# A change to a kernel

A Trainium2 kernel in Tile for eight cores. Each change is traced through the code before it is run; then its result is given, and at the end why.

## The inputs

From the reference program:

~~~python
D_MODEL = 1024
BATCH = 1
SEQ = 512
DEPTH = 2
GRID_W = 64
CTX_LEN = 256
N_MIXERS = 2
N_ATTN_LAYERS = (DEPTH + N_MIXERS - 1) // N_MIXERS
N_RET_LAYERS = DEPTH // N_MIXERS
HEAD_DIM = 64
N_HEADS = D_MODEL // HEAD_DIM
N_KV_HEADS = N_HEADS // 4
GQA_GROUP = N_HEADS // N_KV_HEADS
WINDOW = 128
ATTN_BLOCK = 128
ATTN_PROJ = (N_HEADS + 2 * N_KV_HEADS) * HEAD_DIM
RET_HEADS = D_MODEL // 256
RET_QK_DIM = D_MODEL // RET_HEADS
RET_V_DIM = 2 * D_MODEL // RET_HEADS
RET_VWIDTH = 2 * D_MODEL
RET_CHUNK = 128
RET_PROJ = 2 * D_MODEL + 2 * RET_VWIDTH
D_FF = -(-8 * D_MODEL // (3 * 256)) * 256
ROPE_BASE = 10000.0
EPS = 1e-6
NEG_INF = -1e30
kernel_name = 'hybrid_swa_sink_retention_dit'
_drawn_inputs = setup_float32
def setup_float32(seed: int = 0) -> dict:
    key = jax.random.key(0)
    ks = jax.random.split(key, 19)
    f32 = jnp.float32
    def nrm(k, shape, scale):
        return jax.random.normal(k, shape, f32) * scale
    gamma = 1.0 - 2.0 ** (-5.0 - np.arange(RET_HEADS))
    decay_init = jnp.asarray(np.log(gamma / (1.0 - gamma)), dtype=f32)
    return {
        'x': nrm(ks[0], (BATCH, SEQ, D_MODEL), 1.0),
        'c': nrm(ks[1], (BATCH, D_MODEL), 1.0),
        'ctx': nrm(ks[2], (BATCH, CTX_LEN, D_MODEL), 1.0),
        'c_ctx': nrm(ks[3], (D_MODEL,), 1.0),
        'ada_w': nrm(ks[4], (DEPTH, D_MODEL, 6 * D_MODEL), 0.5 * D_MODEL ** -0.5),
        'ada_b': nrm(ks[5], (DEPTH, 6 * D_MODEL), 0.02),
        'norm1_g': 1.0 + nrm(ks[6], (DEPTH, D_MODEL), 0.02),
        'norm2_g': 1.0 + nrm(ks[7], (DEPTH, D_MODEL), 0.02),
        'ffn_w_in': nrm(ks[8], (DEPTH, D_MODEL, 2 * D_FF), D_MODEL ** -0.5),
        'ffn_w_out': nrm(ks[9], (DEPTH, D_FF, D_MODEL), D_FF ** -0.5),
        'attn_w_qkv': nrm(ks[10], (N_ATTN_LAYERS, D_MODEL, ATTN_PROJ), D_MODEL ** -0.5),
        'attn_q_norm': 1.0 + nrm(ks[11], (N_ATTN_LAYERS, HEAD_DIM), 0.02),
        'attn_k_norm': 1.0 + nrm(ks[12], (N_ATTN_LAYERS, HEAD_DIM), 0.02),
        'attn_sink': nrm(ks[13], (N_ATTN_LAYERS, N_HEADS), 0.5),
        'attn_w_o': nrm(ks[14], (N_ATTN_LAYERS, N_HEADS * HEAD_DIM, D_MODEL), (N_HEADS * HEAD_DIM) ** -0.5),
        'ret_w_qkvg': nrm(ks[15], (N_RET_LAYERS, D_MODEL, RET_PROJ), D_MODEL ** -0.5),
        'ret_decay_logit': decay_init[None, None, :] + nrm(ks[16], (N_RET_LAYERS, 2, RET_HEADS), 0.01),
        'ret_gn_g': 1.0 + nrm(ks[17], (N_RET_LAYERS, RET_VWIDTH), 0.02),
        'ret_w_o': nrm(ks[18], (N_RET_LAYERS, RET_VWIDTH, D_MODEL), RET_VWIDTH ** -0.5),
    }
def setup_float32(seed=0):
    import zlib
    import numpy as np
    out = dict(_drawn_inputs(seed))
    spreads = {}
    factors = {'norm1_g': 7.681,
     'norm2_g': 6.412,
     'attn_q_norm': 8.0,
     'attn_k_norm': 8.0,
     'attn_sink': 8.0,
     'ret_gn_g': 8.0}
    for name, (base, spread) in spreads.items():
        noise = np.random.default_rng([zlib.crc32(name.encode()), seed]).standard_normal(out[name].shape)
        drawn = base * np.exp(spread * noise) if base else spread * noise
        out[name] = jnp.asarray(drawn.astype(out[name].dtype))
    for name, factor in factors.items():
        out[name] = (out[name] * factor).astype(out[name].dtype)
    return out
def setup_inputs():
    return {k: jnp.asarray(v).astype(jnp.bfloat16) for k, v in setup_float32(0).items()}
~~~

## The kernel

This version passes the check below. Parts that the changes do not touch are left out, as marked.

~~~python
import math
import numpy as np
import ml_dtypes
import concourse.bass as bass
from concourse import mybir
BF = mybir.dt.bfloat16
F32 = mybir.dt.float32
I32 = mybir.dt.int32
FR = mybir.dt.float32r
ALU = mybir.AluOpType
AF = mybir.ActivationFunctionType
AX = mybir.AxisListType
G8 = [list(range(8))]
EPS = 1e-6
NEG = -1e30
def input_shard_spec():
    return {"ffn_w_out": (None, ("core_a", "core_b", "hbm"), None)}
def _rope_consts():
    inv16 = 10000.0 ** (-np.arange(0, 32, 2, dtype=np.float64) / 32)
    n = np.arange(512)
    row, col = n // 64, n % 64
    ar, ac = row[:, None] * inv16, col[:, None] * inv16
    cos = np.concatenate([np.cos(ar), np.cos(ar), np.cos(ac), np.cos(ac)], 1)
    sin = np.concatenate([-np.sin(ar), np.sin(ar), -np.sin(ac), np.sin(ac)], 1)
    cos = cos.reshape(4, 128, 64).transpose(1, 0, 2).reshape(128, 256)
    sin = sin.reshape(4, 128, 64).transpose(1, 0, 2).reshape(128, 256)
    return np.concatenate([cos, sin], 1).astype(np.float32)
def _rope_ret_consts():
    inv64 = 10000.0 ** (-np.arange(0, 128, 2, dtype=np.float64) / 128)
    f = np.concatenate([inv64, inv64])[:, None]
    n = np.arange(512)
    ang = np.stack([f * (n // 64)[None, :], f * (n % 64)[None, :]], 1)
    t = np.stack([np.cos(ang), np.sin(ang)], 1)
    t = t.reshape(128, 2, 2, 2, 256).transpose(0, 3, 1, 2, 4)
    return t.reshape(128, 2048).astype(ml_dtypes.bfloat16)
def _mat_consts():
    i = np.arange(128)
    ident = np.eye(128)
    rot = np.zeros((128, 128))
    for m in range(64):
        rot[m + 64, m] = -1.0
        rot[m, m + 64] = 1.0
    prev = np.where(i[None, :] >= i[:, None], 0.0, NEG)
    nxt = np.where(i[None, :] <= i[:, None], 0.0, NEG)
    ones = np.ones((128, 128))
    return np.concatenate([ident, rot, prev, nxt, ones], 1).astype(ml_dtypes.bfloat16)
def kernel(tc, ins, outs):
    nc = tc.nc
    sp, act, dve, pool_e, pe = nc.sync, nc.scalar, nc.vector, nc.gpsimd, nc.tensor
    pid = sp.partition_id()
    pkv = sp.snap(pid // 2)
    const_mat = nc.inline_tensor(_mat_consts(), name="const_mat")
    const_rope = nc.inline_tensor(_rope_consts(), name="const_rope")
    const_rret = nc.inline_tensor(_rope_ret_consts(), name="const_rret")
    K = 1024
    with tc.sbuf_pool(name="cst", bufs=1) as cst, tc.sbuf_pool(name="mem", bufs=1) as mem, tc.psum_pool(name="ps", bufs=8) as ps:
        def bank(shape, dt=F32, name="bk"):
            return ps.tile(shape, dt, name=name, tag="bk", bufs=5)
        def chain(shape, dt=F32, name="ch"):
            return ps.tile(shape, dt, name=name, tag="ch", bufs=3)
        def at(off, shape, dt, name):
            return mem.tile(shape, dt, name=name, offset=int(off * K))
        def bcol(ap, n):
            return ap.unsqueeze(2).to_broadcast([ap.shape[0], ap.shape[1], n])
        def gate(tile_ap, src_ap):
            pool_e.tensor_copy(tile_ap, src_ap)
        xt = at(73, [128, 6, 1024], BF, "xt")
        sp.dma_start(out=xt[:, 4:6, :], in_=ins["ctx"][0, :, :].rearrange("(t p) d -> p t d", p=128))
        vb = cst.tile([48, 128], BF, name="vb")
        act.dma_start(out=vb[0:8, :], in_=ins["c"][0, :].rearrange("(k p) -> k p", p=128))
        act.dma_start(out=vb[8:16, :], in_=ins["c_ctx"][:].rearrange("(k p) -> k p", p=128))
        cm = cst.tile([128, 5, 128], BF, name="cm")
# ... lines 73 to 75 left out
        sp.dma_start(out=ada_a[:], in_=ins["ada_w"][0, :, bass.ds(pid * 256, 256)].rearrange("(k p) f -> p k f", p=128))
        dlog = cst.tile([128, 2], BF, name="dlog")
# ... lines 78 to 81 left out
        sp.dma_start(out=wqkv[:, :, 0:128], in_=wq_src[:, bass.ds(pid * 128, 128)].rearrange("(k p) f -> p k f", p=128))
        for c0, src0 in ((128, 1024), (192, 1280)):
            sp.dma_start(out=wqkv[:, :, c0:c0 + 64], in_=wq_src[:, bass.ds(src0 + pkv * 64, 64)].rearrange("(k p) f -> p k f", p=128))
        NU = 1408
        V = at(33, [128, NU], F32, "V")
        pool_e.iota(V[:], pattern=[[1, NU]], base=-640, channel_multiplier=-1, allow_small_or_imprecise_dtypes=True)
        va = cst.tile([96, 128], BF, name="va")
# ... lines 89 to 91 left out
        gq = cst.tile([128, 2, 64], BF, name="gq")
        pool_e.dma_start(out=gq[:, 0, :], in_=ins["attn_q_norm"][0:1, :].to_broadcast([128, 64]))
        pool_e.dma_start(out=gq[:, 1, :], in_=ins["attn_k_norm"][0:1, :].to_broadcast([128, 64]))
        sc16 = cst.tile([128, 1], F32, name="sc16")
        dve.memset(sc16[:], -math.log(16.0))
        negm = cst.tile([128, 128], BF, name="negm")
        dve.memset(negm[:], -1.0 / 512)
        epsc = cst.tile([128, 1], F32, name="epsc")
        dve.memset(epsc[:], EPS)
        def rstd_act(out, in_, n):
            act.activation(out, in_, AF.Sqrt, bias=epsc[:], scale=1.0 / n)
            dve.reciprocal(out, out)
        def rstd(out, in_, n, name, iters):
            shp = list(out.shape)
            v = cst.tile(shp, F32, name=name + "v", tag=name + "v")
            t = cst.tile(shp, F32, name=name + "t", tag=name + "t")
            dve.tensor_scalar(v[:], in_, 1.0 / n, EPS, ALU.mult, ALU.add)
            dve.tensor_scalar(out.bitcast(I32), v[:].bitcast(I32), -0.5, float(0x5f3759df), ALU.mult, ALU.add)
            for _ in range(iters):
                dve.tensor_tensor(t[:], out, out, ALU.mult)
                dve.scalar_tensor_tensor(t[:], t[:], -0.5, v[:], ALU.mult, ALU.mult)
                dve.scalar_tensor_tensor(out, t[:], 1.5, out, ALU.add, ALU.mult)
        manual = tc.manual_schedule(engines={mybir.EngineType.PE, mybir.EngineType.Activation, mybir.EngineType.DVE})
        manual.__enter__()
        dmy = cst.tile([128, 1], F32, name="dmy")
        act.activation(dmy[:], sc16[:], AF.Exp)
        cvec = cst.tile([128, 50], F32, name="cvec")
        cact = cst.tile([128, 8, 4], BF, name="cact")
        cf = cst.tile([128, 2, 8], F32, name="cf")
        bvec = cst.tile([128, 96], F32, name="bvec")
        identf = cst.tile([128, 128], F32, name="identf")
# ... lines 123 to 125 left out
        gf = cst.tile([128, 3, 64], F32, name="gf")
        gsw = cst.tile([128, 3, 64], F32, name="gsw")
        def gemv_mm(w, nblk, p, b0):
            for b in range(nblk):
                for k in range(8):
                    pe.matmul(p[:, b0 + b, :], lhsT=w[:, k, b * 128:(b + 1) * 128], rhs=cact[:, k, :], start=(k == 0), stop=(k == 7))
        def gemv_out(p, nblk, name):
            s = cst.tile([128, nblk, 2], F32, name=name)
            dve.tensor_copy(s[:], p[:, :, 0:2])
            dve.tensor_tensor(s[:], s[:], p[:, :, 2:4], ALU.add)
            r = cst.tile([128, 8, nblk, 2], F32, name=name + "g")
            return s, r
        def xchg(pairs, kind, stream):
            with tc.collective(replica_groups=G8, shared_outs=[o for o, _, _ in pairs], sems=len(pairs), stream=stream) as cc:
                incs = [cc.remote_dma_broadcast_einops(o, i, remote_sem=cc.sems[n], **{("repeat" if kind == "ag" else "rearrange"): pat}) for n, (o, i, pat) in enumerate(pairs)]
                for n, (o, i, pat) in enumerate(pairs):
                    cc.wait_inc(cc.sems[n], incs[n], acquire=[o])
        Fd = at(161, [128, 1152], F32, "Fd")
        Bd = at(165.5, [128, 1152], F32, "Bd")
        pv = chain([128, 16], BF)
        pe.transpose(pv[:], vb[0:16, :], ident[0:16, 0:16])
        act.activation(cf[:], pv[:].rearrange("p (s k) -> p s k", s=2), AF.Tanh, scale=0.5)
        dve.tensor_scalar(cf[:], cf[:], 0.5, 0.5, ALU.mult, ALU.add)
        dve.tensor_tensor(cf[:], cf[:], pv[:].rearrange("p (s k) -> p s k", s=2), ALU.mult)
# ... lines 150 to 153 left out
        ss0 = cst.tile([128, 6], F32, name="ss0")
        rs0 = cst.tile([128, 6], F32, name="rs0")
# ... lines 156 to 160 left out
        m0a = cst.tile([128, 16, 2], F32, name="m0a")
        A0 = cst.tile([128, 8, 2], F32, name="A0")
        Bb = cst.tile([128, 8, 2], BF, name="Bb")
        def x_transpose(g):
            if g not in xps:
                xps[g] = [bank([128, 4, 256], BF) for _ in range(2)]
            for k in range(8):
                for t in range(2):
                    pe.transpose(xps[g][k // 4][:, k % 4, t * 128:(t + 1) * 128], xt[:, 2 * g + t, k * 128:(k + 1) * 128], ident)
        def x_scale(g):
            for k in (0, 4, 1, 5, 2, 6, 3, 7):
                src, dst, a = xps[g][k // 4][:, k % 4, :], xT[:, k, 256 * g:256 * g + 256], A0[:, k, g // 2:g // 2 + 1]
                if k < 4:
                    dve.tensor_scalar_mul(dst, src, a)
                else:
                    act.activation(dst, src, AF.Copy, scale=a)
        def x_square(t, eng):
            if eng == "act":
                act.activation(junk[:], xt[:, t, :], AF.Square, accum_out=ss0[:, t:t + 1])
            else:
                dve.scalar_tensor_tensor(junk2[:], xt[:, t, :], 1.0, xt[:, t, :], ALU.mult, ALU.mult, accum_out=ss0[:, t:t + 1])
        def qkv(g):
            p = qkv_ps[g]
            for n, k in enumerate((0, 4, 1, 5, 2, 6, 3, 7)):
                for t in range(2):
                    c0 = 256 * g + t * 128
                    pe.matmul(p[:, t, :], lhsT=xT[:, k, c0:c0 + 128], rhs=Wf[:, k, :], start=(n == 0 and t == 0), stop=(n == 7), skip_group_check=True)
        def qkv_bias(s_):
            p = chain([128, 256])
            for k in range(8):
                pe.matmul(p[:], lhsT=Bb[:, k, s_:s_ + 1].to_broadcast([128, 128]), rhs=wqkv[:, k, :], start=(k == 0), stop=(k == 7))
            act.copy(bias0[:, s_, :], p[:])
        QT = at(65, [65, 2, 768], FR, "QT")
        KT = at(85, [65, 768], FR, "KT")
# ... lines 195 to 198 left out
        def qk_a(g):
            o = 121 + 10 * ((g + 1) % 3)
            qp = at(o, [128, 2, 256], F32, f"qp{g}")
            for t in range(2):
                dve.scalar_tensor_tensor(qp[:, t, :], qkv_ps[g][:, t, :], rs0[:, 2 * g + t:2 * g + t + 1], bias0[:, g // 2, :], ALU.mult, ALU.add)
            sq = at(o + 2, [128, 2, 192], F32, f"sq{g}")
            act.activation(sq[:], qp[:, :, 0:192], AF.Square)
            pool_e.tensor_copy(vaug[:, 2 * g:2 * g + 2, 0:64], qp[:, :, 192:256])
            st[g] = qp, sq, o
        def qk_n(g):
            qp, sq, o = st[g]
            s6 = cst.tile([128, 6], F32, name=f"s6{g}")
            r6 = cst.tile([128, 6], F32, name=f"r6{g}")
            dve.reduce_sum(s6[:], sq[:].rearrange("p t (h d) -> p (t h) d", h=3), AX.X)
            rstd_act(r6[:], s6[:], 64)
            st[g] = qp, r6, o
        def qk_f(g):
            qp, r6, o = st[g]
            qf = at(o + 3.5, [128, 2, 3, 64], F32, f"qf{g}")
            dve.tensor_tensor(qf[:], qp[:, :, 0:192].rearrange("p t (h d) -> p t h d", h=3), r6[:].rearrange("p (t h) -> p t h", t=2).unsqueeze(3).to_broadcast([128, 2, 3, 64]), ALU.mult)
            qr = at(o + 8, [128, 2, 3, 64], F32, f"qr{g}")
            if g == 2:
                dve.tensor_tensor(qr[:].rearrange("p t h d -> p t (h d)"), qf[:].rearrange("p t h d -> p t (h d)"), gf[:].rearrange("p h d -> p (h d)").unsqueeze(1).to_broadcast([128, 2, 192]), ALU.mult)
                st[g] = qr, None, None
                return
            sl = slice(2 * g, 2 * g + 2)
            t1 = at(o + 5, [128, 2, 3, 64], F32, f"t1{g}")
            t2 = at(o + 6.5, [128, 2, 3, 64], F32, f"t2{g}")
            pool_e.tensor_tensor(t1[:].rearrange("p t h d -> p (t h d)"), qf[:].rearrange("p t h d -> p (t h d)"), cosg[:, sl, :, :].rearrange("p t h d -> p (t h d)"), ALU.mult)
            v = lambda a: a.rearrange("p t h (a z e) -> p (t h a) z e", a=2, z=2)
            for z in range(2):
                dve.tensor_tensor(v(t2[:])[:, :, z, :], v(qf[:])[:, :, 1 - z, :], v(sing[:, sl, :, :])[:, :, z, :], ALU.mult)
            st[g] = qr, t1, t2
        def qk_t(g):
            qr, t1, t2 = st[g]
            if g != 2:
                dve.tensor_tensor(qr[:], t1[:], t2[:], ALU.add)
            tp = chain([64, 2, 256])
            tk = chain([64, 256])
            for h in (2, 0, 1):
                for t in range(2):
                    dst = tk[:, t * 128:(t + 1) * 128] if h == 2 else tp[:, h, t * 128:(t + 1) * 128]
                    pe.transpose(dst, qr[:, t, h, :], identf[:])
            act.copy(KT[0:64, 256 * g:256 * g + 256], tk[:])
            act.copy(QT[0:64, :, 256 * g:256 * g + 256], tp[:])
        sink8 = cst.tile([128, 2], F32, name="sink8")
        sinkf = cst.tile([128, 2], F32, name="sinkf")
        mx = cst.tile([128, 6, 2, 3], F32, name="mx")
        nm = cst.tile([128, 6, 2], F32, name="nm")
        nmb = cst.tile([128, 6, 2], BF, name="nmb")
        es = cst.tile([128, 6, 2], F32, name="es")
        osend = [cst.tile([128, 8, 32], BF, name=f"osend{g}") for g in range(3)]
        orecv = [cst.tile([128, 8, 32], BF, name=f"orecv{g}") for g in range(3)]
        def neigh(j):
            return [b for b in (j - 1, j, j + 1) if 0 <= b < 4] if j < 4 else []
        def att_max(j):
            loc = neigh(j)
            qcol = slice(j * 128, j * 128 + 128)
            sc = bank([128, 2, 256])
            for h in range(2):
                pe.matmul(sc[:, h, :], lhsT=QT[0:64, h, qcol], rhs=KT[0:64, 512:768], start=True, stop=True)
            dve.reduce_max(mx[:, j, :, 1], sc[:], AX.X)
            if loc:
                for h in range(2):
                    s_ = bank([128, 384])
                    n = len(loc) * 128
                    pe.matmul(s_[:, 0:n], lhsT=QT[0:64, h, qcol], rhs=KT[0:64, loc[0] * 128:loc[0] * 128 + n], start=True, stop=True)
                    for i, b in enumerate(loc):
                        if b != j:
                            pe.matmul(s_[:, i * 128:i * 128 + 128], lhsT=ident, rhs=mprev if b < j else mnext, start=False, stop=True, skip_group_check=True)
                    dve.reduce_max(mx[:, j, h, 2:3], s_[:, 0:n], AX.X)
            dve.reduce_max(nm[:, j, :], mx[:, j, :, :], AX.X)
            dve.tensor_scalar_mul(nmb[:, j, :], nm[:, j, :], -1.0)
            dve.scalar_tensor_tensor(nm[:, j, :], nmb[:, j, :], 0.125, sinkf[:], ALU.mult, ALU.add)
        def att_row(j):
            mr = chain([1, 2, 128])
            for h in range(2):
                pe.matmul(mr[:, h, :], lhsT=nmb[:, j, h:h + 1], rhs=ident, start=True, stop=True)
            act.copy(QT[64:65, :, 128 * j:128 * j + 128], mr[:])
            act.activation(es[:, j, :], nm[:, j, :], AF.Exp)
        PTs, ots = {}, {}
        def blocks_of(j):
            return [(4, None), (5, None)] + [(b, None if b == j else (mnext if b < j else mprev)) for b in neigh(j)]
        def att_exp(j):
            qcol = slice(j * 128, j * 128 + 128)
            blocks = blocks_of(j)
            PTs[j] = PT = at(73 + 2.5 * (j % 4), [128, 5, 2, 128], BF, f"PT{j}")
            for i0 in range(0, len(blocks), 2):
                grp = blocks[i0:i0 + 2]
                sb = bank([128, 2, 2, 128])
                for i, (b, m) in enumerate(grp):
                    pe.matmul(sb[:, i, :, :], lhsT=KT[0:65, b * 128:b * 128 + 128], rhs=QT[0:65, :, qcol], start=True, stop=True)
                    if m is not None:
                        for h in range(2):
                            pe.matmul(sb[:, i, h, :], lhsT=ident, rhs=m, start=False, stop=True, skip_group_check=True)
                act.activation(PT[:, i0:i0 + len(grp), :, :], sb[:, 0:len(grp), :, :], AF.Exp, scale=0.125)
        def att_pv(j):
            blocks, PT = blocks_of(j), PTs[j]
            po = chain([128, 2, 65])
            for h in range(2):
                for i, (b, m) in enumerate(blocks):
                    pe.matmul(po[:, h, :], lhsT=PT[:, i, h, :], rhs=vaug[:, b, :], start=(i == 0), stop=(i == len(blocks) - 1))
            den = cst.tile([128, 2], F32, name=f"den{j}")
            dve.tensor_tensor(den[:], po[:, :, 64], es[:, j, :], ALU.add)
            dve.reciprocal(den[:], den[:])
            ots[j] = ot = cst.tile([128, 2, 64], BF, name=f"ot{j}")
            dve.tensor_tensor(ot[:], po[:, :, 0:64], bcol(den[:], 64), ALU.mult)
        def att_out(j):
            g, i_ = j // 2, j % 2
            pt2 = chain([128, 128], BF)
            pe.transpose(pt2[:], ots[j][:].rearrange("p h d -> p (h d)"), ident)
            act.copy(osend[g][:, 4 * i_:4 * i_ + 4, :], pt2[:].rearrange("p (s t) -> p s t", s=4))
        def o_send(g):
            xchg([(orecv[g][:], osend[g][:], "R p S t -> S p R t")], "a2a", f"g{g}")
        xr = [cst.tile([128, 8, 32], F32, name=f"xr{g}") for g in range(3)]
        hxs = {}
        def residual(p, gv, g):
            tmp = cst.tile([128, 8, 32], F32, name=f"rt{g}", tag=f"rt{g}")
            dve.tensor_tensor(tmp[:], p, bcol(gv, 32), ALU.mult)
            dve.tensor_tensor(xr[g][:], xr[g][:], tmp[:], ALU.add)
        def norm_a(A, g):
            sq = cst.tile([128, 8, 32], BF, name=f"nsq{g}", tag=f"nsq{g}")
            act.activation(sq[:], xr[g][:], AF.Square)
            xa = cst.tile([128, 8, 32], F32, name=f"nxa{g}", tag=f"rt{g}")
            dve.tensor_tensor(xa[:], xr[g][:], bcol(A, 32), ALU.mult)
            return sq, xa
        def norm_b(sx, B, g, with_act=False):
            sq, xa = sx
            p = chain([128, 32])
            for k in range(8):
                pe.matmul(p[:], lhsT=ones, rhs=sq[:, k, :], start=(k == 0), stop=(k == 7))
            r = cst.tile([128, 32], F32, name=f"nr{g}", tag=f"nr{g}")
            if with_act:
                rstd_act(r[:], p[:], 1024)
            else:
                rstd(r[:], p[:], 1024, f"n{g}", 2)
            dve.tensor_tensor(xa[:], xa[:], r[:, None, :].to_broadcast([128, 8, 32]), ALU.mult)
            h = cst.tile([128, 8, 32], BF, name=f"nh{g}", tag=f"nh{g}")
            dve.tensor_tensor(h[:], xa[:], bcol(B, 32), ALU.add)
            hx = at(98 + 4 * g, [128, 8, 256], BF, f"hx{g}")
            xchg([(hx[:].rearrange("p k (r t) -> p k r t", r=8), h[:], "R p k t -> S p k R t")], "ag", f"g{g}")
            hxs[g] = hx
        KS = ((0, 128), (128, 128), (256, 96))
        fas, snds, rcvs = {}, {}, {}
        def ffn_gu(g, win, i):
            o, w = KS[i]
            hx = hxs[g]
            if i == 0:
                fas[g] = at(134 + 1.5 * g, [128, 3, 256], BF, f"fa{g}")
            pg = bank([128, 2, 256])
            for u in range(2):
                for k in range(8):
                    pe.matmul(pg[0:w, u, :], lhsT=win[:, k, 352 * u + o:352 * u + o + w], rhs=hx[:, k, :], start=(k == 0), stop=(k == 7))
            sg = cst.tile([128, 256], BF, name="sg", tag="sg", bufs=3)
            act.activation(sg[0:w, :], pg[0:w, 0, :], AF.Silu)
            dve.tensor_tensor(fas[g][0:w, i, :], pg[0:w, 1, :], sg[0:w, :], ALU.mult)
        def ffn_out(g, wout, q):
            f0 = 2 * q
            if q == 0:
                snds[g] = at(110 + 4 * g, [128, 8, 8, 32], BF, f"snd{g}")
            p = bank([128, 2, 256])
            for f in range(2):
                c0 = (f0 + f) * 128
                for i, (o, w) in enumerate(KS):
                    pe.matmul(p[:, f, :], lhsT=wout[0:w, i, c0:c0 + 128], rhs=fas[g][0:w, i, :], start=(i == 0), stop=(i == 2))
            dst = snds[g][:, :, f0:f0 + 2, :].rearrange("p s f t -> p f s t")
            src = p[:].rearrange("p f (s t) -> p f s t", s=8)
            (act.copy if q % 2 == 0 else dve.tensor_copy)(dst, src)
            if q == 3:
                rcvs[g] = at(122 + 4 * g, [128, 8, 8, 32], BF, f"rcv{g}")
                xchg([(rcvs[g][:].rearrange("p r f t -> p r (f t)"), snds[g][:].rearrange("p s f t -> p s (f t)"), "R p S f -> S p R f")], "a2a", f"g{g}")
        def ffn_sum(g):
            p = chain([128, 8, 32])
            for r in range(8):
                pe.matmul(p[:], lhsT=ident, rhs=rcvs[g][:, r, :, :], start=(r == 0), stop=(r == 7))
            return p[:]
        def load_win(l, off, name, after, us=(0, 1), w=None):
            w = at(off, [128, 8, 704], BF, name) if w is None else w
            for u in us:
                gate(w[0:1, 0, 352 * u:352 * u + 1], after)
                sp.dma_start(out=w[:, :, 352 * u:352 * u + 352], in_=ins["ffn_w_in"][l, :, bass.ds(2816 * u + pid * 352, 352)].rearrange("(k p) f -> p k f", p=128))
            return w
        def load_wout(l, off, name, after):
            w = at(off, [128, 3, 1024], BF, name)
            gate(w[0:1, 0, 0:1], after)
            gate(w[0:1, 2, 0:1], after)
            sp.dma_start(out=w[:, 0:2, :], in_=ins["ffn_w_out"][l, 0:256, :].rearrange("(k p) f -> p k f", p=128))
            sp.dma_start(out=w[0:96, 2, :], in_=ins["ffn_w_out"][l, 256:352, :])
            return w
        dve.tensor_scalar(Fd[:], V[:, 256:1408], 0.0, None, ALU.max)
        dve.tensor_scalar(Bd[:], V[:, 0:1152], 0.0, None, ALU.min)
        def warm(tile_ap, n):
            for _ in range(n):
                pe.matmul(tile_ap, lhsT=ident, rhs=cm[:, 0:4, :], start=True, stop=True)
        def warm_bank(n):
            w_ = bank([128, 512], name="warm")
            warm(w_[:], n)
# ... lines 396 to 398 left out
        lg = cst.tile([128, 2], F32, name="lg")
        nlb = cst.tile([128, 1], F32, name="nlb")
        la = cst.tile([128, 2], F32, name="la")
        dve.tensor_scalar(la[:], dlog[:], -1.0, None, ALU.mult)
        dve.tensor_tensor(la[:], la[:], dlog[:], ALU.max)
        act.activation(la[:], la[:], AF.Exp, scale=-1.0)
        act.activation(la[:], la[:], AF.Ln, bias=1.0)
        pga = chain([128, 2, 4])
        gemv_mm(ada_a, 2, pga, 0)
        qkv_ps[2] = chain([128, 2, 256], name="qkvps2")
        warm(qkv_ps[2][:], 4)
        ms_a, mg_a = gemv_out(pga, 2, "ms_a")
        xchg([(mg_a[:], ms_a[:], "R p b s -> S p R b s")], "ag", None)
        one = ms_a[0:1, 0, 0:1]
        gate(xt[0:1, 0, 0:1], one)
        sp.dma_start(out=xt[:, 0:2, :], in_=ins["x"][0, 0:256, :].rearrange("(t p) d -> p t d", p=128))
        gate(xt[0:1, 2, 0:1], one)
        sp.dma_start(out=xt[:, 2:4, :], in_=ins["x"][0, 256:512, :].rearrange("(t p) d -> p t d", p=128))
        rope = cst.tile([128, 512], F32, name="rope")
        gate(rope[0:1, 0:1], one)
        sp.dma_start(out=rope[:], in_=const_rope[:, :])
        sinkb = cst.tile([128, 2], BF, name="sinkb")
        gate(sinkb[0:1, 0:1], one)
        sp.dma_start(out=sinkb[:], in_=ins["attn_sink"][0:1, bass.ds(pid * 2, 2)].to_broadcast([128, 2]))
        pool_e.tensor_copy(Wf[:, :, 128:256], wqkv[:, :, 128:256])
        ada_b = at(99, [128, 8, 512], BF, "ada_b")
        ada_l1 = at(107, [128, 8, 768], BF, "ada_l1")
        gate(ada_b[0:1, 0, 0:1], one)
        gate(ada_l1[0:1, 0, 0:1], one)
        sp.dma_start(out=ada_b[:], in_=ins["ada_w"][0, :, bass.ds(2048 + pid * 512, 512)].rearrange("(k p) f -> p k f", p=128))
        sp.dma_start(out=ada_l1[:], in_=ins["ada_w"][1, :, bass.ds(pid * 768, 768)].rearrange("(k p) f -> p k f", p=128))
        xown = at(119, [96, 1024], BF, "xown")
        gate(xown[0:1, 0:1], one)
        gate(xown[32:33, 0:1], ms_a[32:33, 0, 0:1])
        gate(xown[64:65, 0:1], ms_a[64:65, 0, 0:1])
        sp.dma_start(out=xown[0:32, :], in_=ins["x"][0, bass.ds(pid * 32, 32), :])
        sp.dma_start(out=xown[32:64, :], in_=ins["x"][0, bass.ds(256 + pid * 32, 32), :])
        sp.dma_start(out=xown[64:96, :], in_=ins["ctx"][0, bass.ds(pid * 32, 32), :])
        vg = cst.tile([2, 128], BF, name="vg")
        gate(vg[0:1, 0:1], one)
        sp.dma_start(out=vg[:], in_=ins["ret_gn_g"][0, bass.ds(pid * 256, 256)].rearrange("(k p) -> k p", p=128))
        pb = chain([128, 96], BF)
        pe.transpose(pb[:], va[:], ident[0:96, 0:96])
        dve.tensor_copy(bvec[:], pb[:])
        pv2 = chain([128, 48], BF)
        pe.transpose(pv2[:], vb[0:48, :], ident[0:48, 0:48])
        dve.tensor_copy(cvec[:, 0:32], pv2[:, 16:48])
# ... lines 446 to 458 left out
        for i in range(2):
            gate(wo0[0:1, 4 * i, 0:1], mid)
            sp.dma_start(out=wo0[:, 4 * i:4 * i + 4, :], in_=ins["attn_w_o"][0, 512 * i:512 * i + 512, :].rearrange("(k p) f -> p k f", p=128))
        win0 = load_win(0, 16, "win0", mid)
        wout0 = load_wout(0, 27, "wout0", mid)
        warm(qkv_ps[2][:], 3)
        x_scale(2)
        dve.tensor_scalar_min(lg[:], dlog[:], 0.0)
        dve.tensor_tensor(lg[:], lg[:], la[:], ALU.subtract)
        dve.tensor_scalar_mul(nlb[:], lg[:, 1:2], -1.0)
        act.activation(dmy[:], epsc[:], AF.Sqrt)
        rstd_act(rs0[:, 4:6], ss0[:, 4:6], 1024)
        qkv_bias(1)
        qkv(2)
        x_transpose(0)
        x_square(0, "act")
        x_square(1, "dve")
        qk_a(2)
        x_scale(0)
        qkv_bias(0)
        xps[1] = [bank([128, 4, 256], BF) for _ in range(2)]
        qkv_ps[0] = bank([128, 2, 256], name="qkvps0")
        qkv_ps[1] = bank([128, 2, 256], name="qkvps1")
        x_transpose(1)
        qkv(0)
        qk_n(2)
        x_scale(1)
        qk_f(2)
        x_square(2, "act")
        x_square(3, "dve")
        qkv(1)
        pool_e.memset(vaug[:, :, 64:65], 1.0)
        pool_e.memset(KT[64:65, :].bitcast(F32), 1.0)
        for h in range(3):
            pool_e.tensor_tensor(cosg[:, :, h, :], rope[:, 0:256].rearrange("p (t d) -> p t d", t=4), gf[:, h:h + 1, :].to_broadcast([128, 4, 64]), ALU.mult)
            pool_e.tensor_tensor(sing[:, :, h, :], rope[:, 256:512].rearrange("p (t d) -> p t d", t=4), gsw[:, h:h + 1, :].to_broadcast([128, 4, 64]), ALU.mult)
        rstd_act(rs0[:, 0:4], ss0[:, 0:4], 1024)
        qk_t(2)
        warm_bank(4)
        qk_a(0)
        qk_a(1)
        qk_n(0)
        qk_n(1)
        act.activation(dmy[:], st[1][1][:, 0:1], AF.Exp)
        dve.tensor_scalar_mul(sink8[:], sinkb[:], 8.0)
        dve.tensor_copy(sinkf[:], sinkb[:])
        dve.tensor_copy(mx[:], sink8[:, None, :, None].to_broadcast([128, 6, 2, 3]))
        att_max(4)
        warm_bank(4)
        qk_f(0)
        att_max(5)
        att_row(4)
        warm_bank(3)
        qk_f(1)
        att_row(5)
        att_exp(4)
        warm_bank(3)
        pgb = chain([128, 10, 4])
        gemv_mm(ada_b, 4, pgb, 0)
        qk_t(0)
        att_exp(5)
        qk_t(1)
        act.activation(Fd[:], Fd[:], AF.Exp, scale=lg[:, 0:1], bias=sc16[:])
        gemv_mm(ada_l1, 6, pgb, 4)
        ms_b, mg_b = gemv_out(pgb, 10, "ms_b")
        xchg([(mg_b[:], ms_b[:], "R p b s -> S p R b s")], "ag", None)
        att_max(0)
        att_pv(4)
        att_max(1)
        att_row(0)
        att_pv(5)
        att_exp(0)
        att_row(1)
        att_out(4)
        att_max(2)
        att_out(5)
        o_send(2)
        att_exp(1)
        att_row(2)
        att_pv(0)
        att_max(3)
        act.activation(Bd[:], Bd[:], AF.Exp, scale=nlb[:], bias=sc16[:])
        for f0 in (0, 4):
            p = chain([128, 4, 96], BF)
            for f in range(4):
                pe.transpose(p[:, f, :], xown[:, (f0 + f) * 128:(f0 + f + 1) * 128], ident[0:96, 0:96])
            for g in (2, 0, 1):
                dve.tensor_copy(xr[g][:, f0:f0 + 4, :], p[:, :, 32 * g:32 * g + 32])
        pg_ = chain([128, 2], BF)
        pe.transpose(pg_[:], vg[:], ident[0:2, 0:2])
        dve.tensor_copy(cvec[:, 48:50], pg_[:])
        m0b = cst.tile([128, 32, 2], F32, name="m0b")
        m1 = cst.tile([128, 48, 2], F32, name="m1")
        for s_ in range(2):
            dve.tensor_tensor(m0b[:, :, s_].rearrange("p (r b) -> p r b", r=8), mg_b[:, :, 0:4, s_], bvec[:, 16:48].rearrange("p (r b) -> p r b", r=8), ALU.add)
        def scale_vec(m, g, name):
            t = cst.tile([128, 8, 2], F32, name=name)
            dve.scalar_tensor_tensor(t[:], m, 1.0, bcol(g, 2), ALU.add, ALU.mult)
            return t
        sA2 = scale_vec(m0b[:, 16:24, :], g2[0], "sA2")
        def mods0(g):
            s_ = g // 2
            return dict(g1=m0b[:, 0:8, s_], A2=sA2[:, :, s_], B2=m0b[:, 8:16, s_], g2=m0b[:, 24:32, s_])
        def mods1(g):
            s_ = g // 2
            return dict(A1=sA1[:, :, s_], B1=m1[:, 0:8, s_], g1=m1[:, 16:24, s_], A2=sA21[:, :, s_], B2=m1[:, 24:32, s_], g2=m1[:, 40:48, s_])
        def o_proj(g):
            p = chain([128, 8, 32])
            for f in range(8):
                for k in range(8):
                    pe.matmul(p[:, f, :], lhsT=wo0[:, k, f * 128:(f + 1) * 128], rhs=orecv[g][:, k, :], start=(k == 0), stop=(k == 7))
            residual(p[:], mods0(g)["g1"], g)
            return norm_a(mods0(g)["A2"], g)
        att_exp(2)
        att_pv(1)
        att_row(3)
        sx2 = o_proj(2)
        att_out(0)
        att_out(1)
        o_send(0)
        att_exp(3)
        act.activation(dmy[:], es[:, 3, 0:1], AF.Silu)
        norm_b(sx2, mods0(2)["B2"], 2)
        att_pv(2)
        att_pv(3)
        att_out(2)
        att_out(3)
        o_send(1)
        pool_e.affine_select(out=Fd[:], in_=Fd[:], pattern=[[1, 1152]], base=-384, channel_multiplier=-1, compare_op=ALU.is_ge, fill=0.0)
        pool_e.affine_select(out=Bd[:], in_=Bd[:], pattern=[[-1, 1152]], base=640, channel_multiplier=1, compare_op=ALU.is_ge, fill=0.0)
        wr = at(33, [128, 8, 1024], BF, "wr")
        wr_src = ins["ret_w_qkvg"][0]
        wr_off = (pkv * 256, 1024 + pkv * 256, 2048 + pid * 256, 4096 + pid * 256)
        def load_wr(i, after):
            gate(wr[0:1, 0, 256 * i:256 * i + 1], after)
            sp.dma_start(out=wr[:, :, 256 * i:256 * i + 256], in_=wr_src[:, bass.ds(wr_off[i], 256)].rearrange("(k p) f -> p k f", p=128))
        wo1 = at(49, [128, 16, 1024], BF, "wo1")
        def load_wo1(i, after):
            gate(wo1[0:1, 2 * i, 0:1], after)
            sp.dma_start(out=wo1[:, 2 * i:2 * i + 2, :], in_=ins["ret_w_o"][0, 256 * i:256 * i + 256, :].rearrange("(k p) f -> p k f", p=128))
        load_wr(1, hxs[2][0:1, 0, 0:1])
        sx0 = o_proj(0)
        norm_b(sx0, mods0(0)["B2"], 0)
        ffn_gu(2, win0, 0)
        sx1 = o_proj(1)
        ffn_gu(2, win0, 1)
        load_wr(2, fas[2][0:1, 1, 0:1])
        ffn_gu(2, win0, 2)
        load_wr(0, fas[2][0:1, 2, 0:1])
        norm_b(sx1, mods0(1)["B2"], 1)
        for s_ in range(2):
            dve.tensor_tensor(m1[:, :, s_].rearrange("p (r b) -> p r b", r=8), mg_b[:, :, 4:10, s_], bvec[:, 48:96].rearrange("p (r b) -> p r b", r=8), ALU.add)
        sA1 = scale_vec(m1[:, 8:16, :], g1[1], "sA1")
        sA21 = scale_vec(m1[:, 32:40, :], g2[1], "sA21")
        for q in range(4):
            ffn_out(2, wout0, q)
            if q == 1:
                load_wr(3, snds[2][0:1, 0, 2, 0:1])
        load_wo1(0, hxs[1][0:1, 0, 0:1])
        Tx = cst.tile([128, 896], F32, name="Tx")
        Tc = cst.tile([128, 2, 512], F32, name="Tc")
        def tab_x(h):
            dve.tensor_tensor(Tx[:, 448 * h:448 * h + 448], Fd[:, 448 * h:448 * h + 448], Bd[:, 256 + 448 * h:704 + 448 * h], ALU.add)
        def tab_c(jc):
            fo = 256 - 128 * jc + 384
            bo = -512 - 128 * jc + 640
            dve.tensor_tensor(Tc[:, jc, :], Fd[:, fo:fo + 512], Bd[:, bo:bo + 512], ALU.add)
        tab_x(0)
        ffn_gu(0, win0, 0)
        load_wo1(1, fas[0][0:1, 0, 0:1])
        tab_x(1)
        ffn_gu(0, win0, 1)
        load_wo1(2, fas[0][0:1, 1, 0:1])
        tab_c(0)
        ffn_gu(0, win0, 2)
        load_wo1(3, fas[0][0:1, 2, 0:1])
        residual(ffn_sum(2), mods0(2)["g2"], 2)
        sx2 = norm_a(mods1(2)["A1"], 2)
        ffn_out(0, wout0, 0)
        ffn_out(0, wout0, 1)
        load_wo1(4, snds[0][0:1, 0, 2, 0:1])
        norm_b(sx2, mods1(2)["B1"], 2)
        ffn_out(0, wout0, 2)
        ffn_out(0, wout0, 3)
        load_wo1(5, snds[0][0:1, 0, 6, 0:1])
        rr = at(155, [128, 2, 2, 2, 256], BF, "rr")
        gate(rr[0:1, 0, 0, 0, 0:1], fas[0][0:1, 0, 0:1])
        sp.dma_start(out=rr[:].rearrange("p a b c d -> p (a b c d)"), in_=const_rret[:, :])
        ffn_gu(1, win0, 0)
        load_wo1(6, fas[1][0:1, 0, 0:1])
        load_wo1(7, fas[1][0:1, 0, 0:1])
        tab_c(1)
        ffn_gu(1, win0, 1)
        win1 = load_win(1, 81, "win1", fas[1][0:1, 1, 0:1], (0,))
        ffn_gu(1, win0, 2)
        load_win(1, 81, "win1", fas[1][0:1, 2, 0:1], (1,), win1)
        wout1 = load_wout(1, 92, "wout1", fas[1][0:1, 2, 0:1])
        residual(ffn_sum(0), mods0(0)["g2"], 0)
        sx0 = norm_a(mods1(0)["A1"], 0)
        ffn_out(1, wout0, 0)
        ffn_out(1, wout0, 1)
        norm_b(sx0, mods1(0)["B1"], 0)
        ffn_out(1, wout0, 2)
        ffn_out(1, wout0, 3)
        qT = at(139, [128, 2, 512], BF, "qT")
        kT = at(141, [128, 2, 768], BF, "kT")
        vt = at(144, [128, 6, 256], BF, "vt")
        oso = [at(147 + g, [128, 8, 2, 32], BF, f"oso{g}") for g in range(2)]
        osg = [at(149 + g, [128, 8, 2, 32], BF, f"osg{g}") for g in range(2)]
        oro = [at(151 + g, [128, 8, 2, 32], BF, f"oro{g}") for g in range(2)]
        org = [at(153 + g, [128, 8, 2, 32], BF, f"org{g}") for g in range(2)]
        fl = lambda a: a.rearrange("p r c t -> p r (c t)")
        def proj(w0, g):
            p = bank([128, 2, 256])
            for jd in range(2):
                for k in range(8):
                    pe.matmul(p[:, jd, :], lhsT=wr[:, k, w0 + 128 * jd:w0 + 128 * jd + 128], rhs=hxs[g][:, k, :], start=(k == 0), stop=(k == 7))
            return p
        def ret_v(g):
            p = bank([128, 2, 256])
            for t in range(2):
                for k in range(8):
                    pe.matmul(p[:, t, :], lhsT=hxs[g][:, k, t * 128:(t + 1) * 128], rhs=wr[:, k, 512:768], start=(k == 0), stop=(k == 7))
            act.copy(vt[:, 2 * g:2 * g + 2, :], p[:])
        def rope_a(w0, g, n):
            p = proj(w0, g)
            raw = at(16 + 5 * n, [128, 2, 256], BF, f"raw{g}{n}")
            act.copy(raw[:], p[:])
            t1 = at(17 + 5 * n, [128, 2, 256], F32, f"rt1{g}{n}")
            dve.tensor_tensor(t1[:], p[:], rr[:, g, 0, :, :], ALU.mult)
            return raw, t1
        def rope_b(rt, dst, g, n):
            raw, t1 = rt
            pr = bank([128, 2, 256])
            pe.matmul(pr[:], lhsT=rotm, rhs=raw[:], start=True, stop=True)
            t2 = at(19 + 5 * n, [128, 2, 256], F32, f"rt2{g}{n}")
            dve.tensor_tensor(t2[:], pr[:], rr[:, g, 1, :, :], ALU.mult)
            dve.tensor_tensor(dst[:, :, 256 * g:256 * g + 256], t1[:], t2[:], ALU.add)
        def ret_g(g):
            p = proj(768, g)
            gs = cst.tile([128, 2, 256], BF, name="gs", tag="gs", bufs=2)
            act.activation(gs[:], p[:], AF.Silu)
            for v in range(2):
                dve.tensor_scalar_mul(osg[g][:, :, v, :], gs[:, v, :].rearrange("p (s t) -> p s t", s=8), gnv[:, v:v + 1])
            xchg([(fl(org[g][:]), fl(osg[g][:]), "R p S f -> S p R f")], "a2a", f"g{g}")
        PTr = [at(26 + 3 * g, [128, 6, 256], BF, f"PTr{g}") for g in range(2)]
        def scores(g, b0):
            p = bank([128, 2, 256])
            for b in range(2):
                for jd in range(2):
                    c0 = (b0 + b) * 128
                    pe.matmul(p[:, b, :], lhsT=kT[:, jd, c0:c0 + 128], rhs=qT[:, jd, 256 * g:256 * g + 256], start=(jd == 0), stop=(jd == 1))
            if b0 == 4:
                dve.tensor_tensor(PTr[g][:, 4:6, :], p[:], Tc[:, :, 256 * g:256 * g + 256], ALU.mult)
            else:
                for b in range(2):
                    c0 = 384 - 128 * (b0 + b) + 256 * g
                    dve.tensor_tensor(PTr[g][:, b0 + b, :], p[:, b, :], Tx[:, c0:c0 + 256], ALU.mult)
        def ret_pv(g):
            p = bank([128, 2, 256])
            for v in range(2):
                for n, b in enumerate((4, 5, 0, 1, 2, 3)):
                    pe.matmul(p[:, v, :], lhsT=vt[:, b, v * 128:(v + 1) * 128], rhs=PTr[g][:, b, :], start=(n == 0), stop=(n == 5))
            act.copy(oso[g][:].rearrange("p s v t -> p v s t"), p[:].rearrange("p v (s t) -> p v s t", s=8))
            xchg([(fl(oro[g][:]), fl(oso[g][:]), "R p S f -> S p R f")], "a2a", f"g{g}")
# ... lines 724 to 751 left out
        ret_pv(1)
        dds, yTs = {}, {}
        def gn_a(g):
            ov = oro[g][:].rearrange("p (h r) c t -> p h (r c) t", r=2)
            pd = bank([128, 4, 4, 32])
            pe.matmul(pd[:], lhsT=ident, rhs=ov, start=True, stop=False)
            for i in range(4):
                pe.matmul(pd[:], lhsT=negm[:], rhs=ov[:, :, i:i + 1, :].to_broadcast([128, 4, 4, 32]), start=False, stop=(i == 3))
            dq = at(4 * g, [128, 4, 4, 32], BF, f"dq{g}")
            act.activation(dq[:], pd[:], AF.Square)
            dds[g] = pd, dq
        def gn_b(g):
            pd, dq = dds[g]
            o = 4 * g
            gv = org[g][:].rearrange("p (h r) c t -> p h (r c) t", r=2)
            pvr = bank([128, 4, 32])
            for i in range(4):
                pe.matmul(pvr[:], lhsT=ones, rhs=dq[:, :, i, :], start=(i == 0), stop=(i == 3))
            y1 = at(o + 1.5, [128, 4, 4, 32], F32, f"y1{g}")
            dve.tensor_tensor(y1[:], pd[:], gv, ALU.mult)
            rv = at(o + 1, [128, 4, 32], F32, f"rv{g}")
            rstd_act(rv[:], pvr[:], 512)
            yTs[g] = yT = cst.tile([128, 16, 32], BF, name=f"yT{g}")
            dve.tensor_tensor(yT[:].rearrange("p (h j) t -> p h j t", h=4), y1[:], rv[:].unsqueeze(2).to_broadcast([128, 4, 4, 32]), ALU.mult)
        wps = {}
        def wo_mm(g, f0, f1):
            if f0 == 0:
                wps[g] = chain([128, 8, 32])
            for f in range(f0, f1):
                for k in range(16):
                    pe.matmul(wps[g][:, f, :], lhsT=wo1[:, k, f * 128:(f + 1) * 128], rhs=yTs[g][:, k, :], start=(k == 0), stop=(k == 15))
            if f1 == 8:
                residual(wps[g][:], mods1(g)["g1"], g)
                return norm_a(mods1(g)["A2"], g)
        def finish(g):
            residual(ffn_sum(g), mods1(g)["g2"], g)
            xb = cst.tile([128, 8, 32], BF, name=f"xb{g}", tag=f"nh{g}")
            dve.tensor_copy(xb[:], xr[g][:])
            return xb
        def store(g, xb):
            pf = chain([32, 8, 128], BF)
            for f in range(8):
                pe.transpose(pf[:, f, :], xb[:, f, :], ident)
            fin = at(8 + 2 * g, [32, 1024], BF, f"fin{g}")
            act.copy(fin[:, 0:512], pf[:, 0:4, :].rearrange("p f d -> p (f d)"))
            dve.tensor_copy(fin[:, 512:1024], pf[:, 4:8, :].rearrange("p f d -> p (f d)"))
            fall = at(33 + 16 * g, [32, 8, 1024], BF, f"fall{g}")
            xchg([(fall[:], fin[:], "R p f -> S p R f")], "ag", f"g{g}")
            sp.dma_start(out=outs[0][0, 256 * g:256 * g + 256, :].rearrange("(r p) f -> p r f", p=32), in_=fall[:])
        gn_a(0)
        gn_b(0)
        gn_a(1)
        wo_mm(0, 0, 4)
        gn_b(1)
        sx0 = wo_mm(0, 4, 8)
        wo_mm(1, 0, 4)
        norm_b(sx0, mods1(0)["B2"], 0, True)
        sx1 = wo_mm(1, 4, 8)
        norm_b(sx1, mods1(1)["B2"], 1, True)
        act.activation(dmy[:], epsc[:], AF.Silu)
        for i in range(3):
            ffn_gu(0, win1, i)
        for q in range(4):
            ffn_out(0, wout1, q)
        ffn_gu(1, win1, 0)
        ffn_gu(1, win1, 1)
        ffn_gu(1, win1, 2)
        xb0 = finish(0)
        for q in range(4):
            ffn_out(1, wout1, q)
        store(0, xb0)
        xb1 = finish(1)
        store(1, xb1)
        manual.__exit__(None, None, None)
~~~

## The check

Each version is built for the chip and then run in the instruction-level simulator with its race detector on. The run must end, and the outputs must be finite and agree with the reference within bounds. A version can fail by a data race, a semaphore race, a deadlock, NaN or inf, wrong values, a read of memory that it has not written, or a refusal by the build. The simulator fills memory that was never written with NaN and refuses most reads of bytes that still belong to an earlier tile. Tile gives a tile its slot at its first write; tiles of one tag take their slots in the order in which the code first writes them, while other ready work may be reordered; a deadlock over slots is found when the kernel is built.

## Change 1, to the kernel above

~~~diff
--- before.py
+++ after.py
@@ -494,49 +494,71 @@
             pool_e.tensor_tensor(sing[:, :, h, :], rope[:, 256:512].rearrange("p (t d) -> p t d", t=4), gsw[:, h:h + 1, :].to_broadcast([128, 4, 64]), ALU.mult)
         rstd_act(rs0[:, 0:4], ss0[:, 0:4], 1024)
         qk_t(2)
-        warm_bank(4)
+        warm_bank(5)
         qk_a(0)
+        dve.tensor_scalar_mul(sink8[:], sinkb[:], 8.0)
+        dve.tensor_copy(sinkf[:], sinkb[:])
+        dve.tensor_copy(mx[:], sink8[:, None, :, None].to_broadcast([128, 6, 2, 3]))
         qk_a(1)
         qk_n(0)
         qk_n(1)
         act.activation(dmy[:], st[1][1][:, 0:1], AF.Exp)
-        dve.tensor_scalar_mul(sink8[:], sinkb[:], 8.0)
-        dve.tensor_copy(sinkf[:], sinkb[:])
-        dve.tensor_copy(mx[:], sink8[:, None, :, None].to_broadcast([128, 6, 2, 3]))
+        qk_f(0)
         att_max(4)
+        warm_bank(6)
+        pgb = chain([128, 10, 4])
+        gemv_mm(ada_b, 4, pgb, 0)
+        warm_bank(5)
+        gemv_mm(ada_l1, 6, pgb, 4)
         warm_bank(4)
-        qk_f(0)
+        qk_f(1)
+        qk_t(0)
         att_max(5)
         att_row(4)
-        warm_bank(3)
-        qk_f(1)
+        att_exp(4)
+        qk_t(1)
+        att_max(0)
         att_row(5)
-        att_exp(4)
-        warm_bank(3)
-        pgb = chain([128, 10, 4])
-        gemv_mm(ada_b, 4, pgb, 0)
-        qk_t(0)
-        att_exp(5)
-        qk_t(1)
-        act.activation(Fd[:], Fd[:], AF.Exp, scale=lg[:, 0:1], bias=sc16[:])
-        gemv_mm(ada_l1, 6, pgb, 4)
         ms_b, mg_b = gemv_out(pgb, 10, "ms_b")
         xchg([(mg_b[:], ms_b[:], "R p b s -> S p R b s")], "ag", None)
-        att_max(0)
+        wr = at(33, [128, 8, 1024], BF, "wr")
+        wr_src = ins["ret_w_qkvg"][0]
+        wr_off = (pkv * 256, 1024 + pkv * 256, 2048 + pid * 256, 4096 + pid * 256)
+        def load_wr(i, after):
+            gate(wr[0:1, 0, 256 * i:256 * i + 1], after)
+            sp.dma_start(out=wr[:, :, 256 * i:256 * i + 256], in_=wr_src[:, bass.ds(wr_off[i], 256)].rearrange("(k p) f -> p k f", p=128))
+        wo1s = {}
+        def load_wo1(i, after):
+            j = i // 4
+            if j not in wo1s:
+                wo1s[j] = at(49 + 16 * j, [128, 8, 1024], BF, f"wo1{j}")
+            k = 2 * (i % 4)
+            gate(wo1s[j][0:1, k, 0:1], after)
+            sp.dma_start(out=wo1s[j][:, k:k + 2, :], in_=ins["ret_w_o"][0, 256 * i:256 * i + 256, :].rearrange("(k p) f -> p k f", p=128))
+        rr = at(155, [128, 2, 2, 2, 256], BF, "rr")
+        load_wr(1, ms_b[0:1, 0, 0:1])
+        load_wr(2, ms_b[0:1, 0, 0:1])
+        att_exp(5)
+        act.activation(Fd[:], Fd[:], AF.Exp, scale=lg[:, 0:1], bias=sc16[:])
+        att_max(1)
+        load_wr(0, nm[0:1, 1, 0:1])
         att_pv(4)
-        att_max(1)
         att_row(0)
+        att_exp(0)
         att_pv(5)
-        att_exp(0)
         att_row(1)
         att_out(4)
         att_max(2)
+        load_wr(3, nm[0:1, 2, 0:1])
         att_out(5)
         o_send(2)
         att_exp(1)
         att_row(2)
         att_pv(0)
         att_max(3)
+        gate(rr[0:1, 0, 0, 0, 0:1], nm[0:1, 3, 0:1])
+        sp.dma_start(out=rr[:].rearrange("p a b c d -> p (a b c d)"), in_=const_rret[:, :])
+        load_wo1(0, nm[0:1, 3, 0:1])
         act.activation(Bd[:], Bd[:], AF.Exp, scale=nlb[:], bias=sc16[:])
         for f0 in (0, 4):
             p = chain([128, 4, 96], BF)
@@ -577,6 +599,9 @@
         att_out(1)
         o_send(0)
         att_exp(3)
+        load_wo1(1, es[0:1, 3, 0:1])
+        load_wo1(2, es[0:1, 3, 0:1])
+        load_wo1(3, es[0:1, 3, 0:1])
         act.activation(dmy[:], es[:, 3, 0:1], AF.Silu)
         norm_b(sx2, mods0(2)["B2"], 2)
         att_pv(2)
@@ -586,25 +611,14 @@
         o_send(1)
         pool_e.affine_select(out=Fd[:], in_=Fd[:], pattern=[[1, 1152]], base=-384, channel_multiplier=-1, compare_op=ALU.is_ge, fill=0.0)
         pool_e.affine_select(out=Bd[:], in_=Bd[:], pattern=[[-1, 1152]], base=640, channel_multiplier=1, compare_op=ALU.is_ge, fill=0.0)
-        wr = at(33, [128, 8, 1024], BF, "wr")
-        wr_src = ins["ret_w_qkvg"][0]
-        wr_off = (pkv * 256, 1024 + pkv * 256, 2048 + pid * 256, 4096 + pid * 256)
-        def load_wr(i, after):
-            gate(wr[0:1, 0, 256 * i:256 * i + 1], after)
-            sp.dma_start(out=wr[:, :, 256 * i:256 * i + 256], in_=wr_src[:, bass.ds(wr_off[i], 256)].rearrange("(k p) f -> p k f", p=128))
-        wo1 = at(49, [128, 16, 1024], BF, "wo1")
-        def load_wo1(i, after):
-            gate(wo1[0:1, 2 * i, 0:1], after)
-            sp.dma_start(out=wo1[:, 2 * i:2 * i + 2, :], in_=ins["ret_w_o"][0, 256 * i:256 * i + 256, :].rearrange("(k p) f -> p k f", p=128))
-        load_wr(1, hxs[2][0:1, 0, 0:1])
         sx0 = o_proj(0)
         norm_b(sx0, mods0(0)["B2"], 0)
         ffn_gu(2, win0, 0)
+        load_wo1(4, fas[2][0:1, 0, 0:1])
         sx1 = o_proj(1)
         ffn_gu(2, win0, 1)
-        load_wr(2, fas[2][0:1, 1, 0:1])
         ffn_gu(2, win0, 2)
-        load_wr(0, fas[2][0:1, 2, 0:1])
+        load_wo1(5, fas[2][0:1, 2, 0:1])
         norm_b(sx1, mods0(1)["B2"], 1)
         for s_ in range(2):
             dve.tensor_tensor(m1[:, :, s_].rearrange("p (r b) -> p r b", r=8), mg_b[:, :, 4:10, s_], bvec[:, 48:96].rearrange("p (r b) -> p r b", r=8), ALU.add)
@@ -613,8 +627,7 @@
         for q in range(4):
             ffn_out(2, wout0, q)
             if q == 1:
-                load_wr(3, snds[2][0:1, 0, 2, 0:1])
-        load_wo1(0, hxs[1][0:1, 0, 0:1])
+                load_wo1(6, snds[2][0:1, 0, 2, 0:1])
         Tx = cst.tile([128, 896], F32, name="Tx")
         Tc = cst.tile([128, 2, 512], F32, name="Tc")
         def tab_x(h):
@@ -625,34 +638,25 @@
             dve.tensor_tensor(Tc[:, jc, :], Fd[:, fo:fo + 512], Bd[:, bo:bo + 512], ALU.add)
         tab_x(0)
         ffn_gu(0, win0, 0)
-        load_wo1(1, fas[0][0:1, 0, 0:1])
+        load_wo1(7, fas[0][0:1, 0, 0:1])
         tab_x(1)
         ffn_gu(0, win0, 1)
-        load_wo1(2, fas[0][0:1, 1, 0:1])
+        win1 = load_win(1, 81, "win1", fas[0][0:1, 1, 0:1], (0,))
         tab_c(0)
         ffn_gu(0, win0, 2)
-        load_wo1(3, fas[0][0:1, 2, 0:1])
+        load_win(1, 81, "win1", fas[0][0:1, 2, 0:1], (1,), win1)
         residual(ffn_sum(2), mods0(2)["g2"], 2)
         sx2 = norm_a(mods1(2)["A1"], 2)
         ffn_out(0, wout0, 0)
         ffn_out(0, wout0, 1)
-        load_wo1(4, snds[0][0:1, 0, 2, 0:1])
+        wout1 = load_wout(1, 92, "wout1", snds[0][0:1, 0, 2, 0:1])
         norm_b(sx2, mods1(2)["B1"], 2)
         ffn_out(0, wout0, 2)
         ffn_out(0, wout0, 3)
-        load_wo1(5, snds[0][0:1, 0, 6, 0:1])
-        rr = at(155, [128, 2, 2, 2, 256], BF, "rr")
-        gate(rr[0:1, 0, 0, 0, 0:1], fas[0][0:1, 0, 0:1])
-        sp.dma_start(out=rr[:].rearrange("p a b c d -> p (a b c d)"), in_=const_rret[:, :])
         ffn_gu(1, win0, 0)
-        load_wo1(6, fas[1][0:1, 0, 0:1])
-        load_wo1(7, fas[1][0:1, 0, 0:1])
         tab_c(1)
         ffn_gu(1, win0, 1)
-        win1 = load_win(1, 81, "win1", fas[1][0:1, 1, 0:1], (0,))
         ffn_gu(1, win0, 2)
-        load_win(1, 81, "win1", fas[1][0:1, 2, 0:1], (1,), win1)
-        wout1 = load_wout(1, 92, "wout1", fas[1][0:1, 2, 0:1])
         residual(ffn_sum(0), mods0(0)["g2"], 0)
         sx0 = norm_a(mods1(0)["A1"], 0)
         ffn_out(1, wout0, 0)
@@ -779,7 +783,7 @@
                 wps[g] = chain([128, 8, 32])
             for f in range(f0, f1):
                 for k in range(16):
-                    pe.matmul(wps[g][:, f, :], lhsT=wo1[:, k, f * 128:(f + 1) * 128], rhs=yTs[g][:, k, :], start=(k == 0), stop=(k == 15))
+                    pe.matmul(wps[g][:, f, :], lhsT=wo1s[k // 8][:, k % 8, f * 128:(f + 1) * 128], rhs=yTs[g][:, k, :], start=(k == 0), stop=(k == 15))
             if f1 == 8:
                 residual(wps[g][:], mods1(g)["g1"], g)
                 return norm_a(mods1(g)["A2"], g)
~~~

### Trace

1. Hunks in order.
 - Attention start: `warm_bank` counts change. `sink8`/`sinkf`/`mx` set-up moves between `qk_a(0)` and `qk_a(1)`. `qk_f(0)` goes before `att_max(4)`. `pgb` (tag "ch", 3 slots) and both `gemv_mm` calls go before `qk_t(0)`. `att_row`, `att_exp`, `att_max` and `qk_t` are interleaved differently.
 - `wr` (33 KiB), `rr` (155) and the loaders move up. `wo1` becomes `wo1s[0]` (49) and `wo1s[1]` (65).
 - Loads 1 to 3 of `wo1s` go after `att_exp(3)`, and loads 4 to 7 spread over the FFN of groups 2 and 0.
 - `win1` (81) and `wout1` (92) move into group 0's FFN.
 - `wo_mm` reads `wo1s[k // 8][:, k % 8, ...]`.

2. The moved `mx` set-up. The line `dve.tensor_copy(mx[:], sink8[...])` must precede the reductions that overwrite columns 1 and 2. On DVE it now sits before `qk_a(1)`, and `att_max(4)` follows later. `sinkb` is loaded by a DMA gated on `ms_a`, well above. The wait it adds on DVE depends on nothing later. This closes.

3. Does `act.activation(dmy[:], st[1][1][:, 0:1], AF.Exp)` still find `r6`? `st[1]` is `(qp, r6, o)` after `qk_n(1)`, and only `qk_f(1)` replaces it, further down. The call comes before both `qk_f` calls, so it reads `r6`.

4. Can "ch" run dry while `pgb` is held?
 - First writes now run: `pgb`, `tk`/`tp` of group 0, `mr` of block 4, `tk`/`tp` of group 1, `mr` of block 5. `gemv_out` reads `pgb` only after that.
 - With slot A held by `pgb`, group 0 takes B and C. `mr` for block 4 needs one of those back.
 - Its releases are `act.copy(KT...)` and `act.copy(QT[0:64...])` in `qk_t(0)`, which precede `att_row(4)` on ACT. They need only the PE transposes, already issued.
 - Next, `qk_t(1)` needs two slots. The copy of `mr` is earlier on ACT, also before `att_exp(4)`. Then `mr` for block 5 waits for the `qk_t(1)` copies, earlier again.
 - Would strict rotation send a later tile to A? The earlier version already held `pgb` across four such tiles (`qk_t(0)` and `qk_t(1)`), more than two other slots could rotate through, so slots come from what is free. No cycle.

5. Cross-engine order around these calls.
 - DVE: `qk_f(0)`, `att_max(4)`, `qk_f(1)`, the add of `qk_t(0)`, `att_max(5)`, the add of `qk_t(1)`, `att_max(0)`, `gemv_out`.
 - PE: `att_max(4)`, GEMVs, `qk_t(0)`, `att_max(5)`, `att_row(4)`, `att_exp(4)`, `qk_t(1)`, `att_max(0)`, `att_row(5)`.
 - `att_row(4)` needs `nmb[:, 4, :]`, done before the `qk_f(1)` work on DVE. `att_exp(4)` needs QT row 64, copied by ACT in `att_row(4)`. `qk_t(1)` needs `t1` from Pool and `t2` from DVE, both from `qk_f(1)` above.
 - "bk" tiles are consumed in the same order as they are written. Five slots cover the three of `att_max(0)`, and `warm_bank` tiles have no reader to wait for. Each wait points back in program order.

6. Do the score blocks see written keys? `att_max(0)` takes `loc = [0, 1]`, KT columns 0 to 255, written by `qk_t(0)`. `att_max(1)` takes `[0, 1, 2]`, columns 0 to 383, of which the last 128 come from `qk_t(1)`, already called. `att_max(4)` and `att_max(5)` read columns 512 to 767 from `qk_t(2)`. `att_exp(0)` follows `att_row(0)`. All are written first.

7. `att_exp(0)` now precedes `att_pv(5)`. PT offsets are `73 + 2.5 * (j % 4)`: PT4 and PT0 at 73, PT5 and PT1 at 75.5. `att_pv(4)` reads PT4 before `att_exp(0)`, and `att_pv(5)` reads PT5 before `att_exp(1)`. Does `xt` (73 to 85) outlive the earlier `att_exp(4)`? Its printed readers, `x_transpose(1)` and `x_square(3)`, lie above. This holds.

8. `pgb` contents. Blocks 0 to 3 come from `ada_b`, blocks 4 to 9 from `ada_l1`. Each block's eight-matmul group finishes before the next begins. By the Trainium skill's PSUM page, a starting matmul clears written bits over the bank, not data, so finished blocks survive. The warm-up matmuls use another tile. `gemv_out` follows both. Values stand.

9. `wr`, 33 to 49 KiB, first written after `ms_b`. `V` takes 33 to 38.5 and is read only by the early `Fd` and `Bd` lines. Offsets of `xT`, `Wf`, `wqkv`, `cosg`, `sing` are in left-out lines; of these, `qkv`, `qkv_bias` and `qk_f` are the last printed readers and all precede the new gate. Columns 0, 256, 512 and 768 are gated one at a time, then overwritten by their own DMA.

10. `wo1s[0]`, 49 to 65 KiB, is first written after `att_max(3)`, while attention still uses QT (65 to 71) and PT (73 to 83). Does it touch them? 128 x 8 x 1024 in bf16 is 16384 bytes per partition, ending exactly at 65. The first load with `i = 4`, j = 1, comes after `ffn_gu(2, win0, 0)`, behind `att_exp(3)` and `att_pv(3)`, the last readers of QT and PT. Index check: i = 0 gives k = 0, i = 3 gives 6; i = 4 gives tile 1 with k = 0, i = 7 gives 6. `wo_mm` with k = 15 reads tile 1, row 7, written by i = 7. `fall1` at 49 to 65 comes after all four `wo_mm` calls.

11. `rr`, 155 to 159 KiB, after `att_max(3)`. The qk work tiles end at 141 + 9.5 = 150.5; `org` ends at 155; Fd begins at 161. A left-out tile there would be one of the q/k inputs or `junk`, the output of `x_square`, whose printed uses are over.

12. `win1` spans 81 to 92, over PT3 (80.5 to 83) and KT (85 to 88), both finished before group 0's FFN. `wo1s[1]` ends at 81. `wout1` spans 92 to 98, below `hx0` at 98. Its gate reads `snds[0][0:1, 0, 2, 0:1]`, written by `ffn_out(0, wout0, 1)`, just above.

13. Gate operands: `nm`, `es`, `ms_b`, `fas` and `snds` are all SBUF, single elements. Pool cannot access PSUM by the Trainium skill, and none is there. `es[0:1, 3, 0:1]` is written by `att_row(3)`, before `att_exp(3)`; `nm` rows 1, 2 and 3 follow their own `att_max`.

14. Weighing. No printed line yields a fault. The riskiest new access is the early write of `wo1s[0]` during attention, closed by its split end at 65 KiB and the later call with `i = 4`. The early `wr` depends partly on unseen offsets, but its neighbours' printed last uses come first. The exchanges keep their order. The forecast is a pass.

Verdict before the run: it passes the check (chance of passing: 83 in 100).

### Result

The version passed the check.

## Why change 1 passed

A near version deadlocked:

~~~text
concourse.bass_interp.DeadlockException: Deadlock detected!
Tile wo1_708 (needed by I-862, InstTensorCopy from kernel.py::66) is waiting for a slot of tag 'offset=50176 bytes=32768 bufs=1 align_bytes=32' of pool 'mem' (bufs=1); live tiles on the bytes of that tag's free slots: QT_167.
If tiles on the same bytes must be live at the same time, give one of them other bytes, for example with offset= or a larger ring window.
Core 0, ins I-863, InstDMACopy from kernel.py::533 deadlocked waiting for instruction I-862, InstTensorCopy from kernel.py::66 to complete in instruction I-863
[cut]
~~~

From that version to this one:

~~~diff
--- before.py
+++ after.py
@@ -528,8 +528,12 @@
             gate(wr[0:1, 0, 256 * i:256 * i + 1], after)
             sp.dma_start(out=wr[:, :, 256 * i:256 * i + 256], in_=wr_src[:, bass.ds(wr_off[i], 256)].rearrange("(k p) f -> p k f", p=128))
-        wo1 = at(49, [128, 16, 1024], BF, "wo1")
+        wo1s = {}
         def load_wo1(i, after):
-            gate(wo1[0:1, 2 * i, 0:1], after)
-            sp.dma_start(out=wo1[:, 2 * i:2 * i + 2, :], in_=ins["ret_w_o"][0, 256 * i:256 * i + 256, :].rearrange("(k p) f -> p k f", p=128))
+            j = i // 4
+            if j not in wo1s:
+                wo1s[j] = at(49 + 16 * j, [128, 8, 1024], BF, f"wo1{j}")
+            k = 2 * (i % 4)
+            gate(wo1s[j][0:1, k, 0:1], after)
+            sp.dma_start(out=wo1s[j][:, k:k + 2, :], in_=ins["ret_w_o"][0, 256 * i:256 * i + 256, :].rearrange("(k p) f -> p k f", p=128))
         rr = at(155, [128, 2, 2, 2, 256], BF, "rr")
         load_wr(1, ms_b[0:1, 0, 0:1])
@@ -780,5 +784,5 @@
             for f in range(f0, f1):
                 for k in range(16):
-                    pe.matmul(wps[g][:, f, :], lhsT=wo1[:, k, f * 128:(f + 1) * 128], rhs=yTs[g][:, k, :], start=(k == 0), stop=(k == 15))
+                    pe.matmul(wps[g][:, f, :], lhsT=wo1s[k // 8][:, k % 8, f * 128:(f + 1) * 128], rhs=yTs[g][:, k, :], start=(k == 0), stop=(k == 15))
             if f1 == 8:
                 residual(wps[g][:], mods1(g)["g1"], g)
~~~

The riskiest point is writing the `ret_w_o` weights while attention still uses the bytes above them. `QT = at(65, [65, 2, 768], FR, "QT")` holds 65 to 71 KiB. In the near version `wo1 = at(49, [128, 16, 1024], BF, "wo1")` is one tile of 32768 bytes, 49 to 81 KiB. Its first write is the gate of `load_wo1(0, nm[0:1, 3, 0:1])`, and that write needs the whole slot. The message says so: `wo1_708` waits for the slot at offset 50176 (49 KiB), and the live tile there is `QT_167`.

QT is still to be read and written at that place: `att_row(3)`, `att_exp(2)` and `att_exp(3)` come later. The message names only the gate and its DMA, so the rest of the circle is inferred: the 32768 bytes also cover PT2 (78 to 80.5 KiB) and the first half KiB of PT3, which `att_exp(2)` and `att_exp(3)` first write after the gate in the code, and QT is not released until both have run.

Here `wo1s[j] = at(49 + 16 * j, [128, 8, 1024], BF, f"wo1{j}")` makes two tiles of 16384 bytes. Loads 0 to 3 touch only 49 to 65 KiB, which ends where QT begins. Tile 1, 65 to 81 KiB, gets its first write at `load_wo1(4, fas[2][0:1, 0, 0:1])`, after `att_exp(3)` and `att_pv(3)`. That a slot is taken whole at first write is the settled rule for Tile; the overlap is in the code and the message.

On a chip. No chip run of this version is shown, and a pass in the simulator leaves that open.

The trace in hindsight. The forecast was right. Step 10 decided it: 128-partition tiles of 8 x 1024 bf16 are 16384 bytes, 49 to 65 KiB, and the second tile starts late.

Step 4 holds: the earlier version did keep `pgb` across "four such tiles (`qk_t(0)` and `qk_t(1)`)" and passed, which strict rotation over three slots would not allow. The new order has six tiles over that span, `mr` of blocks 4 and 5 included, and it passed too.

Steps 9 and 11 lean on left-out lines for the offsets of `xT`, `Wf`, `wqkv` and the rope tables; the pass closes them for the simulator.

To carry over. When a prefetch into a fixed-offset tile is moved earlier, add up the whole tile's bytes, not just the slice loaded first, and check every tile on those bytes for uses still to come after the first write.
